# Two SwiGLU feed-forwards around stick-breaking, dilated and cross attention branches

A Trainium2 kernel in raw Bass, and a series of changes to it. Each change is traced through the code, then its result is given.

The kernel runs one layer as a sequence of weight units, each a 128-row block that is loaded into one of two `raw` slots. The scalar engine writes its high part with `split_hi`, the vector engine writes the remainder with `split_lo`, and the tensor engine multiplies both parts out of four `w_hi`/`w_lo` slots into four two-bank pairs of `ps`. The feed-forwards work in groups of two tiles: a `Fori` loop of five turns, two groups per turn, runs `gate_up` for one group and then `down` for the group before it, and `add_down` adds the result into `xT`. Between the feed-forwards come projections with per-head norms, three attention branches, a gated merge and an output projection. Engines are ordered only by counting semaphores, such as `hi_done`, `split_done`, `unit_done` and `down_added`, whose awaited values are computed from unit, tile and group numbers.

## The inputs

The reference program's inputs, by name, type and shape:

~~~text
x: float32 [1, 1024, 1024]
mem: float32 [1, 256, 1024]
rel_bias: float32 [32, 6]
ffn1_norm: float32 [1, 1024]
ffn1_w_gu: float32 [1, 1024, 5632]
ffn1_w_down: float32 [1, 2816, 1024]
mix_norm: float32 [1, 1024]
mem_norm: float32 [1, 1024]
w_in: float32 [1, 1024, 5632]
w_mem_kv: float32 [1, 1024, 512]
dil_q_gain: float32 [1, 64]
dil_k_gain: float32 [1, 64]
x_q_gain: float32 [1, 64]
x_k_gain: float32 [1, 64]
w_br_sb: float32 [1, 384, 1024]
w_br_dil: float32 [1, 128, 1024]
w_br_x: float32 [1, 256, 1024]
w_out: float32 [1, 1024, 1024]
ffn2_norm: float32 [1, 1024]
ffn2_w_gu: float32 [1, 1024, 5632]
ffn2_w_down: float32 [1, 2816, 1024]
~~~

## The kernel

This version passes the check below. Parts that the changes do not touch are left out, as marked.

~~~python
from contextlib import ExitStack
import numpy as np
import concourse.bass as bass
from concourse import mybir
P = 128
D = 1024
S = 1024
DT = D // P
FF = 2816
FT = FF // P
MEM = 256
MB = MEM // P
HD = 64
HS, HDL, HX = 6, 6, 4
NG = 3
EPS = 1e-6
NEG = -1e30
GT = 2
NGRP = FT // GT
NRAW, NW = 2, 4
AHEAD = 2
BODY = 6 * GT
U_MEM = 0
U_FFN1 = U_MEM + 4
FFN_UNITS = 3 * FT
U_SB = U_FFN1 + FFN_UNITS
U_DIL = U_SB + 9
U_QX = U_DIL + 9
U_MERGE = U_QX + 2
U_OUT = U_MERGE + 4 * DT
U_FFN2 = U_OUT + DT
UNITS = U_FFN2 + FFN_UNITS
BR = (HS * HD + 2 * HD + HX * HD) // P
BR_OF = ((0, 3), (3, 4), (4, 6))
STRIP = 15 * P
G2_AT, G0_AT, G1_AT = 0, 8 * P, 10 * P
DIL = ((128, 1), (512, 4), (2048, 16))
TOE = 1152
F32 = mybir.dt.float32
F32R = mybir.dt.float32r
ALU = mybir.AluOpType
ACT = mybir.ActivationFunctionType
AX = mybir.AxisListType
PROJ = [("norm", MEM), ("norm", MEM), ("turn", MEM), ("turn", MEM)]
PROJ += [("copy", S), ("copy", S), ("turn", S)] * 3
PROJ += [("norm", S)] * 6 + [("turn", S)] * 3 + [("norm", S)] * 2
PR_SB, PR_DIL, PR_QX = 4, 13, 22
def count_before(kinds, n):
    return sum(k in kinds for k, _ in PROJ[:n])
def bank_pieces(lo, hi):
    return [(a, b) for a, b in ((lo, min(hi, 512)), (max(lo, 512), hi)) if a < b]
def layer(nc, x, mem, weights, gains, head_gains, rel_bias, consts, onehot, out):
    ctx = ExitStack()
    with ctx:
        base = -(-nc.sbuf_base // 64) * 64
        def at(name, off, shape, dt=F32):
            return nc.alloc_sbuf_tensor_at(name, shape, dt, offset=base + off)
        def sem(name):
            return ctx.enter_context(nc.semaphore(name))
        K = 1024
        XT = 0
        HH, HL = 32 * K, 64 * K
        RAW = 96 * K
        WH, WL = RAW + 4 * K * NRAW, RAW + 4 * K * (NRAW + NW)
        MISC = WL + 4 * K * NW
        AR = MISC + 10 * K
# ... lines 67 to 137 left out
        ps = ctx.enter_context(nc.psum_tensor("ps", [P, 4, 1024], F32))
        x_keep = nc.dram_tensor("x_keep", (P, DT * S), F32, kind="Internal").ap()
        toe_keep = nc.dram_tensor("toe_keep", (2, P, NG * TOE), F32, kind="Internal").ap()
# ... lines 141 to 164 left out
        xa_z, xa_max, xa_sub, xa_exp, xa_sum, xa_rden, xa_prob = (
            sem(f"xa_{n}") for n in ("z", "max", "sub", "exp", "sum", "rden", "prob"))
        xa_turned, xa_pT, xa_pv, xa_o = (sem(f"xa_{n}") for n in ("turned", "pT", "pv", "o"))
        o_hi_done, o_split = sem("o_hi_done"), sem("o_split")
# ... lines 169 to 172 left out
        y_turned, y_ready, y_out = sem("y_turned"), [sem("y_ready0"), sem("y_ready1")], [sem("y_out0"), sem("y_out1")]
        def after(eng, s, value):
            if not isinstance(value, int) or value > 0:
                eng.wait_ge(s, value)
        def at_turn(k, i, step=BODY):
            return k if i is None else step * i + k
        def o_tile(i):
            return o_sb[:, i, :] if i < 3 else o_dil[:, :] if i == 3 else o_x[:, i - 4, :]
        def merged_tile(m):
            return merged[:, m, :] if m < 6 else merged2[:, m - 6, :]
        def v_dil(g):
            return d_v[:, g] if g < 2 else d_v2
        def proj_dest(n):
            if n < 2:
                return mkT[:, n, :]
            if n < 4:
                return mv[:, :, (n - 2) * P:(n - 1) * P]
            if n < PR_DIL:
                return (sb_q[:, :], sb_k[:, :], sb_v[:, :, :])[(n - 4) % 3]
            if n < PR_DIL + 6:
                return d_qk[:, n - PR_DIL, :]
            if n < PR_QX:
                return v_dil(n - PR_DIL - 6)[:, :, :]
            return x_q[:, n - PR_QX, :]
        def proj_gain(n):
            return 3 if n < 2 else 0 if n < PR_DIL + 3 else 1 if n < PR_QX else 2
        def sum_count(s):
            head, i = divmod(s, 8)
            return head * 13 + (1 + 2 * i if i < 7 else 13)
        def ps_flat(lo, hi):
            return ps[:, 0:2, :].rearrange("p a b -> p (a b)")[:, lo:hi]
        def d_chunks(n):
            return sum(-(-len(dilated_plan(i % 8)[1]) // 4) for i in range(n))
# ... lines 206 to 244 left out
        def _(act):
            def split_hi(k, i=None):
                if i is None and k >= UNITS:
                    return
                act.wait_ge(raw_in[k % NRAW], 16 * (at_turn(k // NRAW, i, BODY // NRAW) + 1))
                after(act, unit_done, at_turn(k, i) - NW + 1)
                nc.scalar.activation(w_hi[:, k % NW].rearrange("p a b -> p (a b)"), raw[:, k % NRAW, :],
                                     ACT.Copy).then_inc(hi_done, 1)
            def square(r, k):
                sq, acc, rB, hf = norm_bufs[r // 2]
                if k > 2:
                    act.wait_ge(acc_done, 7 * r + k - 2)
                nc.scalar.activation(sq[:, k % 2, :] if k else acc[:], xT[:, k, :], ACT.Square).then_inc(sq_done, 1)
            def norm(r):
                sq, acc, rB, hf = norm_bufs[r // 2]
                act.wait_ge(ss_done, r + 1)
                nc.scalar.activation(rB[:], ps[:, 0, :], ACT.Ln, bias=eps_d[:, 0:1]).then_inc(ln_done, 1)
                act.wait_ge(ln_done, r + 1)
                nc.scalar.activation(rB[:], rB[:], ACT.Exp, scale=-0.5).then_inc(rstd_done, 1)
                for k in range(DT):
                    act.wait_ge(hf_done, 8 * r + k + 1)
                    nc.scalar.activation(h_hi[:, k, :], hf[:, k % 2, :], ACT.Copy).then_inc(h_hi_done, 1)
            def ffn_tile(k, t, i=None):
                split_hi(k + AHEAD, i)
                act.wait_ge(unit_done, at_turn(k, i) + 1)
                after(act, glu_done, at_turn(t, i, 2 * GT) - 1)
                nc.scalar.activation(silu[:, t % 2, :], ps[:, 0, :], ACT.Silu).then_inc(silu_done, 1)
                split_hi(k + 1 + AHEAD, i)
            def ffn(f, u0):
                t0, u1 = FT * f, u0 + 2 * GT
                for q in range(GT):
                    ffn_tile(u0 + 2 * q, t0 + q)
                with act.Fori(0, (NGRP - 1) // 2) as i:
                    for half in range(2):
                        k = u1 + 3 * GT * half
                        for q in range(GT):
                            ffn_tile(k + 2 * q, t0 + GT * (1 + half) + q, i)
                        for q in range(GT):
                            split_hi(k + 2 * GT + q + AHEAD, i)
                for q in range(GT):
                    split_hi(u0 + FFN_UNITS - GT + q + AHEAD)
            def proj(n, u):
                split_hi(u + AHEAD)
                kind, w = PROJ[n]
                if kind == "norm":
                    i = count_before(("norm",), n)
                    act.wait_ge(pr_copied, n + 1)
                    if i:
                        act.wait_ge(pr_aux, count_before(("norm", "turn"), n))
                    nc.scalar.activation(pr_sq[:, 0:w], proj_dest(n), ACT.Square).then_inc(pr_sq_done, 1)
            def proj_aux(n):
                kind, w = PROJ[n]
                if kind == "norm":
                    i, a = count_before(("norm",), n), count_before(("norm", "turn"), n)
                    act.wait_ge(pr_aux, a + 1)
                    after(act, pr_final, a)
                    nc.scalar.activation(pr_rs[:, 0:w], ps[:, 3, 0:w], ACT.Ln, bias=eps_h[:, 0:1]).then_inc(pr_ln, 1)
                    act.wait_ge(pr_ln, i + 1)
                    nc.scalar.activation(pr_rs[:, 0:w], pr_rs[:, 0:w], ACT.Exp, scale=-0.5).then_inc(pr_rstd, 1)
            def projections(n0, n1, u0):
                for n in range(n0, n1):
                    proj(n, u0 + n - n0)
                    if n > n0:
                        proj_aux(n - 1)
                proj_aux(n1 - 1)
            act.preload_act_table_set("natural_log_exp_and_others")
            act.wait_ge(mem_in, 16)
            for b in range(MB):
                if b:
                    act.wait_ge(m_ss_done, b)
                nc.scalar.activation(m_sq[:], m_nat[:, b, :], ACT.Square, accum_out=m_ss[:, b:b + 1]).then_inc(m_ss_done, 1)
            act.wait_ge(m_ss_done, MB)
            act.wait_ge(consts_ready, 2)
            nc.scalar.activation(m_rs[:], m_ss[:], ACT.Ln, bias=eps_d[:, 0:1]).then_inc(m_rs_done, 1)
            act.wait_ge(m_rs_done, 1)
            nc.scalar.activation(m_rs[:], m_rs[:], ACT.Exp, scale=-0.5).then_inc(m_rs_done, 1)
            act.wait_ge(toe_kept, NG + 1)
            for hh in range(2):
                act.dma_start(toe_keep[hh:hh + 1, :, :], toe[hh:hh + 1, :].unsqueeze(1).to_broadcast([1, P, NG * TOE])
                              ).then_inc(toe_out, 16)
            for k in range(DT):
                act.wait_ge(mT_done, k + 1)
                nc.scalar.activation(mT_hi[:, k, :], mT[:, k, :], ACT.Copy).then_inc(mT_hi_done, 1)
            split_hi(0)
            split_hi(1)
            projections(0, 4, U_MEM)
            act.wait_ge(xT_done, 8)
            for k in range(DT):
                square(0, k)
            norm(0)
            ffn(0, U_FFN1)
            act.preload_act_table_set("natural_log_exp_and_others")
            for k in range(DT):
                act.wait_ge(down_added, DT * (NGRP - 1) + k + 1)
                square(1, k)
            norm(1)
            act.wait_ge(h_ready, 16)
            act.dma_start(x_keep[:, :], xT[:, :, :].rearrange("p k s -> p (k s)")).then_inc(x_kept, 16)
            def sb_explog(s):
                a = (7 - s % 8) * P
                act.wait_ge(sb_z, s + 1)
                after(act, sb_sp_ready, s - 1)
                nc.scalar.activation(sb_l[:, s % 2, a:], ps[:, s % 2, a:], ACT.Abs).then_inc(sb_abs, 1)
                act.wait_ge(sb_abs, s + 1)
                nc.scalar.activation(sb_l[:, s % 2, a:], sb_l[:, s % 2, a:], ACT.Exp, scale=-1.0).then_inc(sb_exp, 1)
                act.wait_ge(sb_exp, s + 1)
                nc.scalar.activation(sb_l[:, s % 2, a:], sb_l[:, s % 2, a:], ACT.Ln, bias=1.0).then_inc(sb_ln, 1)
            def sb_weights(s):
                a = (7 - s % 8) * P
                act.wait_ge(sb_cum, s + 1)
                after(act, sb_av, s - 1)
                nc.scalar.activation(sb_a[:, s % 2, a:], ps[:, s % 2, a:], ACT.Exp).then_inc(sb_a_ready, 1)
            for pair in range(3):
# ... lines 358 to 371 left out
            for n in range(16):
# ... lines 373 to 380 left out
                for c in range(-(-len(blocks) // 4)):
                    w = min(4, len(blocks) - 4 * c) * P
                    act.wait_ge(d_turned, chunks + 1)
                    after(act, d_pv, chunks - 1)
                    nc.scalar.activation(d_pT[:, chunks % 2, 0:w], ps[:, 2, (chunks % 2) * 512:(chunks % 2) * 512 + w],
                                         ACT.Copy).then_inc(d_pT_ready, 1)
# ... lines 387 to 399 left out
            for m in range(DT):
                u = U_MERGE + 4 * m
                for b in range(3):
                    split_hi(u + b + AHEAD)
                    act.wait_ge(unit_done, u + b + 1)
                    if b:
                        after(act, gated_sum, 2 * (m - 1) + b)
                    else:
                        after(act, gated, 3 * (m - 1) + 1)
                    nc.scalar.activation(gate[:, b, :], ps[:, b, :], ACT.Sigmoid).then_inc(gate_done, 1)
                split_hi(u + 3 + AHEAD)
            act.wait_ge(gated_sum, 16)
            act.dma_start(x_back[:, :, :].rearrange("p k s -> p (k s)"), x_keep[:, :]).then_inc(x_back_in, 16)
            for m in range(DT):
                nc.scalar.activation(h_hi[:, m, :], merged_tile(m), ACT.Copy).then_inc(mg_hi_done, 1)
            act.preload_act_table_set("natural_log_exp_and_others")
            for m in range(DT):
                split_hi(U_OUT + m + AHEAD)
                act.wait_ge(x_added, m + 1)
                square(2, m)
            norm(2)
            ffn(1, U_FFN2)
            for b in range(0, 8, 2):
                act.wait_ge(y_turned, b + 1)
                after(act, y_out[0], 16 * (b // 2))
                nc.scalar.activation(y_nat[:, 0, :], ps[:, 0, :], ACT.Copy).then_inc(y_ready[0], 1)
        def d_out(dve, n):
            hh, b = divmod(n, 8)
            dve.wait_ge(d_pv, d_chunks(n + 1))
            nc.vector.tensor_copy(o_dil[hh * HD:hh * HD + HD, b * P:(b + 1) * P],
                                  ps[hh * HD:hh * HD + HD, 3, (n % 2) * 512:(n % 2) * 512 + P]).then_inc(d_o, 1)
        @block.vector
        def _(dve):
            def split_lo(k, i=None):
                if i is None and k >= UNITS:
                    return
                dve.wait_ge(hi_done, at_turn(k, i) + 1)
                nc.vector.tensor_tensor(w_lo[:, k % NW].rearrange("p a b -> p (a b)"), raw[:, k % NRAW, :],
                                        w_hi[:, k % NW].rearrange("p a b -> p (a b)").bitcast(F32),
                                        ALU.subtract).then_inc(split_done, 1)
            def square_sum(r, k):
                sq, acc, rB, hf = norm_bufs[r // 2]
                dve.wait_ge(sq_done, 8 * r + k + 1)
                if k > 1:
                    dve.wait_ge(acc_done, 7 * r + k - 1)
                nc.vector.tensor_tensor(acc[:], acc[:], sq[:, k % 2, :], ALU.add).then_inc(acc_done, 1)
            def norm_rest(r, gain):
                sq, acc, rB, hf = norm_bufs[r // 2]
                dve.wait_ge(rstd_done, r + 1)
                for k in range(DT + 1):
                    if k < DT:
                        if k > 1:
                            dve.wait_ge(h_ready, 8 * r + k - 1)
                        nc.vector.scalar_tensor_tensor(out=hf[:, k % 2, :], in0=xT[:, k, :], scalar=g32[:, gain, k:k + 1],
                                                       in1=rB[:], op0=ALU.mult, op1=ALU.mult).then_inc(hf_done, 1)
                    if k:
                        dve.wait_ge(h_hi_done, 8 * r + k)
                        nc.vector.tensor_tensor(h_lo[:, k - 1, :], hf[:, (k - 1) % 2, :],
                                                h_hi[:, k - 1, :].bitcast(F32), ALU.subtract).then_inc(h_ready, 1)
            def glu_tile(k, t, slot, i=None):
                split_lo(k - 1 + AHEAD, i)
                split_lo(k + AHEAD, i)
                count = at_turn(t, i, 2 * GT)
                dve.wait_ge(unit_done, at_turn(k, i) + 1)
                dve.wait_ge(silu_done, count + 1)
                after(dve, a_ready, count - 1)
                nc.vector.scalar_tensor_tensor(out=glu[:, t % 2, :], in0=silu[:, t % 2, :], scalar=0.5, in1=ps[:, 1, :],
                                               op0=ALU.mult, op1=ALU.mult).then_inc(glu_done, 1)
                dve.wait_ge(glu_done, count + 1)
                nc.vector.tensor_copy(a_hi[:, slot, :], glu[:, t % 2, :]).then_inc(a_hi_done, 1)
                dve.wait_ge(a_hi_done, count + 1)
                nc.vector.tensor_tensor(a_lo[:, slot, :], glu[:, t % 2, :], a_hi[:, slot, :].bitcast(F32),
                                        ALU.subtract).then_inc(a_ready, 1)
            def add_down(g, k, i=None, finish=None):
                for m in range(DT):
                    if m in (2, 4):
                        split_lo(k + m // 2 - 2 + AHEAD, i)
                    if m < DT - 1:
                        dve.wait_ge(down_done, at_turn((DT - 1) * g + m + 1, i, 2 * (DT - 1)))
                    else:
                        dve.wait_ge(unit_done, at_turn(k + 1, i))
                    nc.vector.tensor_tensor(xT[:, m, :], xT[:, m, :], ps[:, 2 + m % 2, :], ALU.add).then_inc(down_added, 1)
                    if finish:
                        finish(m)
            def ffn(f, u0, finish=None):
                t0, g0, u1 = FT * f, NGRP * f, u0 + 2 * GT
                for q in range(GT):
                    glu_tile(u0 + 2 * q + 1, t0 + q, q)
                with dve.Fori(0, (NGRP - 1) // 2) as i:
                    for half in range(2):
                        k = u1 + 3 * GT * half
                        for q in range(GT):
                            glu_tile(k + 2 * q + 1, t0 + GT * (1 + half) + q, GT * (1 - half) + q, i)
                        add_down(g0 + half, k + 3 * GT - 1, i)
                add_down(g0 + NGRP - 1, u0 + FFN_UNITS - 1, None, finish)
            def proj(n, u):
                split_lo(u + AHEAD)
                kind, w = PROJ[n]
                dve.wait_ge(unit_done, u + 1)
                if kind == "turn":
                    after(dve, pr_aux, count_before(("norm", "turn"), n))
                    nc.vector.tensor_copy(pr_vT[:, 0:w], ps[:, n % 2, 0:w]).then_inc(pr_copied, 1)
                elif kind == "copy" and (n - PR_SB) % 3 == 0:
                    nc.vector.tensor_scalar(proj_dest(n), ps[:, n % 2, :], HD ** -0.5, None, ALU.mult).then_inc(pr_copied, 1)
                else:
                    nc.vector.tensor_copy(proj_dest(n), ps[:, n % 2, 0:w]).then_inc(pr_copied, 1)
            def proj_aux(n):
                kind, w = PROJ[n]
                i, a = count_before(("norm",), n), count_before(("norm", "turn"), n)
                if kind == "norm":
                    dve.wait_ge(pr_rstd, i + 1)
                    c = proj_gain(n)
                    nc.vector.scalar_tensor_tensor(out=proj_dest(n), in0=proj_dest(n), scalar=hg[:, c:c + 1],
                                                   in1=pr_rs[:, 0:w], op0=ALU.mult, op1=ALU.mult).then_inc(pr_final, 1)
                elif kind == "turn":
                    dve.wait_ge(pr_aux, a + 1)
                    nc.vector.tensor_copy(proj_dest(n), ps[:, 2, 0:w].rearrange("p (b c) -> p b c", c=P)).then_inc(pr_final, 1)
            def projections(n0, n1, u0):
                for n in range(n0, n1):
                    proj(n, u0 + n - n0)
                    if n > n0:
                        proj_aux(n - 1)
                proj_aux(n1 - 1)
# ... lines 523 to 545 left out
            for k in range(DT):
                dve.wait_ge(mT_hi_done, k + 1)
                nc.vector.tensor_tensor(mT_lo[:, k, :], mT[:, k, :], mT_hi[:, k, :].bitcast(F32),
                                        ALU.subtract).then_inc(mT_split, 1)
            split_lo(0)
            split_lo(1)
            projections(0, 4, U_MEM)
            for b in range(8):
                dve.wait_ge(x_turned, b + 1)
                nc.vector.tensor_copy(xT[:, :, b * P:(b + 1) * P], ps[:, b % 2, :].rearrange("p (k s) -> p k s", s=P)
                                      ).then_inc(xT_done, 1)
            for k in range(1, DT):
                square_sum(0, k)
            norm_rest(0, 0)
            dve.wait_ge(toe_out, 32)
            ffn(0, U_FFN1, lambda m: square_sum(1, m - 1) if m > 1 else None)
            square_sum(1, DT - 1)
            norm_rest(1, 1)
            def sb_softplus(s):
                a = (7 - s % 8) * P
                dve.wait_ge(sb_ln, s + 1)
                if s >= 2:
                    dve.wait_ge(sb_cum, s - 1)
                    dve.wait_ge(sb_sum_ready, sum_count(s - 2))
                nc.vector.scalar_tensor_tensor(out=sb_sp[:, s % 2, a:], in0=ps[:, s % 2, a:], scalar=0.0,
                                               in1=sb_l[:, s % 2, a:], op0=ALU.max, op1=ALU.add).then_inc(sb_soft, 1)
                dve.wait_ge(sb_soft, s + 1)
                nc.vector.tensor_tensor(sb_sp[:, s % 2, a:a + P], sb_sp[:, s % 2, a:a + P], causal,
                                        ALU.mult).then_inc(sb_sp_ready, 1)
            def sb_out(head):
                r = (head % 2) * HD
                dve.wait_ge(sb_av, 8 * head + 8)
                nc.vector.tensor_copy(o_sb[r:r + HD, head // 2, :], ps[r:r + HD, 2, :]).then_inc(sb_o, 1)
# ... lines 579 to 591 left out
            for n in range(16):
# ... lines 593 to 600 left out
                if len(segs) == 1:
                    nc.vector.tensor_tensor_reduce(d_p[:, n % 2, lo:hi], ps_flat(lo, hi), bias[:, hh, lo:hi], 1.0, -3e38,
                                                   ALU.add, ALU.max, b_max[:, 0:1]).then_inc(d_biased, 1)
                else:
                    for c, d in segs:
                        nc.vector.tensor_tensor(d_p[:, n % 2, c:d], ps_flat(c, d), bias[:, hh, c:d], ALU.add).then_inc(d_gap, 1)
                    nc.vector.memset(d_p[:, n % 2, segs[0][1]:segs[1][0]], NEG).then_inc(d_gap, 1)
                    gap_done += 3
                    dve.wait_ge(d_gap, gap_done)
                    nc.vector.tensor_reduce(b_max[:, 0:1], d_p[:, n % 2, lo:hi], AX.X, ALU.max).then_inc(d_biased, 1)
                dve.wait_ge(d_biased, n + 1)
                nc.vector.tensor_scalar(b_nmax[:], b_max[:], -1.0, None, ALU.mult).then_inc(d_negmax, 1)
                dve.wait_ge(d_exp, n + 1)
                after(dve, d_prob, n)
                nc.vector.reciprocal(b_rden[:], b_den[:]).then_inc(d_rden, 1)
                dve.wait_ge(d_rden, n + 1)
# ... lines 617 to 622 left out
            for n in range(8):
# ... lines 624 to 626 left out
                dve.wait_ge(xa_z, n + 1)
                after(dve, xa_prob, n)
                nc.vector.tensor_reduce(x_max[:], z, AX.X, ALU.max).then_inc(xa_max, 1)
                dve.wait_ge(xa_max, n + 1)
                if n:
# ... lines 632 to 648 left out
            for m in range(DT):
                u = U_MERGE + 4 * m
                for q in range(4):
                    split_lo(u + q + AHEAD)
                for b in range(3):
                    pair = (3, 0, 1)[b]
                    dve.wait_ge(gate_done, 3 * m + b + 1)
                    if b < 2:
                        dve.wait_ge(br_done, 2 * m + b + 1)
                    else:
                        dve.wait_ge(unit_done, u + 4)
                    to = merged_tile(m) if b == 0 else gate[:, b, :]
                    nc.vector.tensor_tensor(to, gate[:, b, :], ps[:, pair, :], ALU.mult).then_inc(gated, 1)
                for b in range(1, 3):
                    dve.wait_ge(gated, 3 * m + 3)
                    if b == 2:
                        dve.wait_ge(gated_sum, 2 * m + 1)
                    nc.vector.tensor_tensor(merged_tile(m), merged_tile(m), gate[:, b, :], ALU.add).then_inc(gated_sum, 1)
            for m in range(DT):
                dve.wait_ge(mg_hi_done, m + 1)
                nc.vector.tensor_tensor(h_lo[:, m, :], merged_tile(m), h_hi[:, m, :].bitcast(F32),
                                        ALU.subtract).then_inc(mg_split, 1)
            dve.wait_ge(x_back_in, 16)
            dve.wait_ge(mg_split, DT)
            for m in range(DT):
                split_lo(U_OUT + m + AHEAD)
                dve.wait_ge(unit_done, U_OUT + m + 1)
                nc.vector.tensor_tensor(xT[:, m, :], x_back[:, m, :], ps[:, 2 + m % 2, :], ALU.add).then_inc(x_added, 1)
                if m > 1:
                    square_sum(2, m - 1)
            square_sum(2, DT - 1)
            norm_rest(2, 2)
            ffn(1, U_FFN2)
            for b in range(1, 8, 2):
                dve.wait_ge(y_turned, b + 1)
                after(dve, y_out[1], 16 * (b // 2))
                nc.vector.tensor_copy(y_nat[:, 1, :], ps[:, 1, :]).then_inc(y_ready[1], 1)
        @block.tensor
        def _(pe):
            def mm(o, a, b, start, stop):
                return pe.matmul(o, a, b, start=start, stop=stop, skip_group_check=True)
            def product(pair, slot, hi, lo, width, tiles=DT, w0=0, there=None):
                halves = [(c, min(c + 512, width)) for c in range(0, width, 512)]
                for k in range(tiles):
                    if there:
                        there(k)
                    first, final = k == 0, k == tiles - 1
                    for c, d in halves:
                        mm(ps[:, pair, c:d], w_hi[:, slot, w0 + k, :], hi(k)[:, c:d], first, False)
                        mm(ps[:, pair, c:d], w_hi[:, slot, w0 + k, :], lo(k)[:, c:d], False, False)
                    for c, d in halves:
                        last = mm(ps[:, pair, c:d], w_lo[:, slot, w0 + k, :], hi(k)[:, c:d], False, final)
                return last
            def hh(k):
                return h_hi[:, k, :]
            def hl(k):
                return h_lo[:, k, :]
            def gate_up(k, t, i=None, there=None):
                for part in range(2):
                    pe.wait_ge(split_done, at_turn(k, i) + part + 1)
                    after(pe, (silu_done, glu_done)[part], at_turn(t, i, 2 * GT))
                    product(part, (k + part) % NW, hh, hl, S, there=there if part == 0 else None).then_inc(unit_done, 1)
            def down(g, k, slot, i=None):
                pe.wait_ge(split_done, at_turn(k, i) + GT)
                pe.wait_ge(a_ready, at_turn(GT * g, i, 2 * GT) + GT)
                for m in range(DT):
                    pair = 2 + m % 2
                    if m >= 2 or i is None:
                        pe.wait_ge(down_added, at_turn(DT * g, i, 2 * DT) + m - 1)
                    for q in range(GT):
                        s = (k + q) % NW
                        for c in (0, 512):
                            mm(ps[:, pair, c:c + 512], w_hi[:, s, m, :], a_hi[:, slot + q, c:c + 512], q == 0, False)
                            mm(ps[:, pair, c:c + 512], w_hi[:, s, m, :], a_lo[:, slot + q, c:c + 512], False, False)
                        for c in (0, 512):
                            last = mm(ps[:, pair, c:c + 512], w_lo[:, s, m, :], a_hi[:, slot + q, c:c + 512], False, q == GT - 1)
                    if m < DT - 1:
                        last.then_inc(down_done, 1)
                    else:
                        last.then_inc(unit_done, GT)
            def ffn(f, u0, r):
                t0, g0, u1 = FT * f, NGRP * f, u0 + 2 * GT
                gate_up(u0, t0, there=lambda k: pe.wait_ge(h_ready, 8 * r + k + 1))
                for q in range(1, GT):
                    gate_up(u0 + 2 * q, t0 + q)
                with pe.Fori(0, (NGRP - 1) // 2) as i:
                    for half in range(2):
                        k = u1 + 3 * GT * half
                        for q in range(GT):
                            gate_up(k + 2 * q, t0 + GT * (1 + half) + q, i)
                        down(g0 + half, k + 2 * GT, GT * half, i)
                down(g0 + NGRP - 1, u0 + FFN_UNITS - GT, 0)
            def norm_sum(r):
                acc = norm_bufs[r // 2][1]
                pe.wait_ge(acc_done, 7 * r + 7)
                for c in (0, 512):
                    last = mm(ps[:, 0, c:c + 512], ones, acc[:, c:c + 512], True, True)
                last.then_inc(ss_done, 1)
            def proj(n, u, hi, lo, there=None):
                kind, w = PROJ[n]
                pe.wait_ge(split_done, u + 1)
                if n >= 2:
                    pe.wait_ge(pr_copied, n - 1)
                product(n % 2, u % NW, hi, lo, w, there=there).then_inc(unit_done, 1)
            def proj_aux(n):
                kind, w = PROJ[n]
                i, a = count_before(("norm",), n), count_before(("norm", "turn"), n)
                if kind == "norm":
                    pe.wait_ge(pr_sq_done, i + 1)
                    after(pe, pr_final, a)
                    for c in range(0, w, 512):
                        d = min(w, c + 512)
                        last = mm(ps[:, 3, c:d], head_ones, pr_sq[:, c:d], True, True)
                    last.then_inc(pr_aux, 1)
                elif kind == "turn":
                    pe.wait_ge(pr_copied, n + 1)
                    after(pe, pr_final, a)
                    for b in range(w // P):
                        last = pe.transpose(ps[:, 2, b * P:(b + 1) * P], pr_vT[:, b * P:(b + 1) * P], ident)
                    last.then_inc(pr_aux, 1)
            def projections(n0, n1, u0, hi, lo, there=None):
                for n in range(n0, n1):
                    proj(n, u0 + n - n0, hi, lo, there if n == n0 else None)
                    if n > n0:
                        proj_aux(n - 1)
                proj_aux(n1 - 1)
# ... lines 775 to 792 left out
            pe.wait_ge(mT_done, DT)
            projections(0, 4, U_MEM, lambda k: mT_hi[:, k, :], lambda k: mT_lo[:, k, :],
                        there=lambda k: pe.wait_ge(mT_split, k + 1))
            pe.wait_ge(pr_copied, 4)
            pe.wait_ge(pr_final, 4)
            for b in range(8):
# ... lines 799 to 804 left out
            norm_sum(0)
            ffn(0, U_FFN1, 0)
            norm_sum(1)
            def sb_scores(s):
                head, j = s // 8, 7 - s % 8
                r = (head % 2) * HD
                after(pe, sb_a_ready, s - 1)
                for c, d in bank_pieces(j * P, S):
                    last = mm(ps[:, s % 2, c:d], sb_k[r:r + HD, j * P:(j + 1) * P], sb_q[r:r + HD, c:d], True, False)
                last.then_inc(sb_z, 1)
            def sb_cumulate(s):
                j = 7 - s % 8
                pe.wait_ge(sb_sp_ready, s + 1)
                if j < 7:
                    pe.wait_ge(sb_sum_ready, sum_count(s - 1))
                for c, d in bank_pieces(j * P, S):
                    mm(ps[:, s % 2, c:d], neg_tri, sb_sp[:, s % 2, c:d], False, False)
                for c, d in bank_pieces((j + 1) * P, S):
                    mm(ps[:, s % 2, c:d], neg_ones, sb_sum[:, s % 2, c:d], False, False)
                mm(ps[:, s % 2, j * P:(j + 1) * P], ident, neg_mask, False, True).then_inc(sb_cum, 1)
            def sb_values(s):
                head, j = s // 8, 7 - s % 8
                r = (head % 2) * HD
                pe.wait_ge(sb_a_ready, s + 1)
                if j == 7:
                    after(pe, sb_o, head)
                for c, d in bank_pieces(j * P, S):
                    last = mm(ps[r:r + HD, 2, c:d], sb_v[:, j, r:r + HD], sb_a[:, s % 2, c:d], j == 7 or (j == 3 and c < 512), j == 0)
                last.then_inc(sb_av, 1)
            for pair in range(3):
                there = (lambda k: pe.wait_ge(h_ready, 8 + k + 1)) if pair == 0 else None
                after(pe, sb_o, 2 * pair)
                projections(PR_SB + 3 * pair, PR_SB + 3 * pair + 3, U_SB + 3 * pair, hh, hl, there)
                pe.wait_ge(pr_copied, PR_SB + 3 * pair + 3)
                pe.wait_ge(pr_final, count_before(("norm", "turn"), PR_SB + 3 * pair + 3))
                s0 = 16 * pair
                sb_scores(s0)
# ... lines 842 to 849 left out
            projections(PR_DIL, PR_QX, U_DIL, hh, hl)
            pe.wait_ge(pr_copied, PR_QX)
            pe.wait_ge(pr_final, count_before(("norm", "turn"), PR_QX))
            def d_scores(n):
                head, b = divmod(n, 8)
                r = head * HD
                after(pe, d_biased, n)
                q = lambda g: d_qk[r:r + HD, g, b * P:(b + 1) * P]
                kk = lambda g, c, d: d_qk[r:r + HD, 3 + g, c:d]
                a = (7 - b) * P
                for c, d in bank_pieces(a, 1024):
                    mm(ps_flat(c, d), q(2), kk(2, c - a, d - a), True, True)
                lo = max(b - 1, 0)
                mm(ps_flat(G0_AT + (lo - b + 1) * P, G0_AT + 2 * P), q(0), kk(0, lo * P, (b + 1) * P), True, True)
                for i in range(min(b, 4) + 1):
                    last = mm(ps_flat(G1_AT + i * P, G1_AT + (i + 1) * P), q(1), kk(1, (b - i) * P, (b - i + 1) * P), True, True)
                last.then_inc(d_z, 1)
            def d_values(n):
# ... lines 868 to 873 left out
                for c in range(nch + 1):
                    if c < nch:
                        ch = chunk0 + c
                        after(pe, d_pT_ready, ch - 1)
                        for i, (at_, _, _) in enumerate(blocks[4 * c:4 * c + 4]):
                            col = (ch % 2) * 512 + i * P
# ... lines 880 to 896 left out
            projections(PR_QX, PR_QX + 2, U_QX, hh, hl)
            pe.wait_ge(pr_copied, PR_QX + 2)
            pe.wait_ge(pr_final, count_before(("norm", "turn"), PR_QX + 2))
            for n in range(8):
                h, half = divmod(n, 2)
# ... lines 902 to 919 left out
            for m in range(DT):
                u = U_MERGE + 4 * m
                for b in range(3):
# ... lines 923 to 925 left out
                    if m and b == 2:
                        pe.wait_ge(gate_done, 3 * m)
                    product(b, (u + b) % NW, hh, hl, S).then_inc(unit_done, 1)
                pe.wait_ge(split_done, u + 4)
                if m == 0:
                    pe.wait_ge(o_split, BR)
                for b in range(3):
# ... lines 933 to 937 left out
                    product((3, 0, 1)[b], (u + 3) % NW, lambda k: oM_hi[:, k0 + k, :], lambda k: oM_lo[:, k0 + k, :], S,
                            tiles=k1 - k0, w0=k0).then_inc(br_done if b < 2 else unit_done, 1)
            for m in range(DT):
                u = U_OUT + m
                pe.wait_ge(split_done, u + 1)
                if m >= 2:
                    pe.wait_ge(x_added, m - 1)
                product(2 + m % 2, u % NW, hh, hl, S, there=(lambda k: pe.wait_ge(mg_split, k + 1)) if m == 0 else None
                        ).then_inc(unit_done, 1)
            norm_sum(2)
            ffn(1, U_FFN2, 2)
            pe.wait_ge(down_added, 16 * NGRP)
            for b in range(8):
                after(pe, y_ready[b % 2], b // 2)
# ... lines 952 to 954 left out
def dilated_plan(b):
    g2 = [((7 - b + k) * P, 2, k) for k in range(b + 1)]
    g0 = [(G0_AT + (k - b + 1) * P, 0, k) for k in range(max(b - 1, 0), b + 1)]
    g1 = [(G1_AT + i * P, 1, b - i) for i in range(min(b, 4) + 1)]
    end = G1_AT + (min(b, 4) + 1) * P
    segs = [((7 - b) * P, end)] if b else [(7 * P, 8 * P), (9 * P, end)]
    return segs, g2 + g0 + g1
def dilated_windows():
    back = TOE - 1 - P
    return ([(2, G2_AT, 8 * P, back - 7 * P), (0, G0_AT, 2 * P, back - P)]
            + [(1, G1_AT + i * P, P, back - i * P) for i in range(5)])
def t5_bucket(dist):
    exact, last, farthest = 16, 31, 2048
    if dist < exact:
        return dist
    f = np.float32
    large = exact + int(f(np.log(f(dist) / f(exact))) / f(np.log(farthest / exact)) * f(exact))
    return min(large, last)
def bias_onehot():
    t = np.zeros((33, NG, TOE), np.float32)
    for g, (w, d) in enumerate(DIL):
        for x in range(TOE):
            dist = S - 1 - x
            ok = 0 <= dist <= w and dist % d == 0
            t[t5_bucket(dist) if ok else 32, g, x] = 1.0
    return t.reshape(33, NG * TOE)
def constants():
    i, j = np.arange(P)[:, None], np.arange(P)[None, :]
    one = np.ones((P, P))
    tiles = [i == j, -1.0 * (i >= j), -one, one, i // HD == j // HD, i < j, NEG * (i >= j)]
    return np.ascontiguousarray(np.stack([np.asarray(t, np.float32) for t in tiles], axis=1))
def column_units(w, tiles):
    n = w.shape[0] // P
    return [w[:, c * P:(c + 1) * P].reshape(n, P, P).transpose(1, 0, 2).reshape(P, n * P) for c in tiles]
def swiglu_units(w_gu, w_down):
    def gu(g):
        return column_units(w_gu, [c for t in range(GT * g, GT * g + GT) for c in (t, FT + t)])
    def down(g):
        return [w_down[f * P:(f + 1) * P] for f in range(GT * g, GT * g + GT)]
    units = gu(0)
    for g in range(1, NGRP):
        units += gu(g) + down(g - 1)
    return units + down(NGRP - 1)
def weight_units(w_mem_kv, f1_gu, f1_down, w_in, w_br, w_out, f2_gu, f2_down):
    units = column_units(w_mem_kv, range(4)) + swiglu_units(f1_gu, f1_down)
    units += column_units(w_in, [q + 3 * i for q in range(3) for i in range(3)])
    units += column_units(w_in, range(9, 20))
    for m in range(DT):
        units += column_units(w_in, [20 + b * DT + m for b in range(3)])
        units += [np.pad(column_units(w_br, [m])[0], ((0, 0), (0, (DT - BR) * P)))]
    units += column_units(w_out, range(DT)) + swiglu_units(f2_gu, f2_down)
    return np.ascontiguousarray(np.stack(units))
_ORDER = ["x", "mem", "weights", "gains", "head_gains", "rel_bias", "consts", "onehot"]
def kernel(**inputs):
# ... lines 1009 to 1012 left out
    arrays = {
# ... lines 1014 to 1018 left out
        "head_gains": np.stack([np.tile(a[n][0], 2) for n in ("dil_q_gain", "dil_k_gain", "x_q_gain", "x_k_gain")], axis=1),
# ... lines 1020 to 1025 left out
    args = [nc.dram_tensor(f"in_{n}", arrays[f"in_{n}"].shape, F32, kind="ExternalInput").ap() for n in _ORDER]
    out = nc.dram_tensor("out_0", (S, D), F32, kind="ExternalOutput").ap()
# ... lines 1028 to 1031 left out
~~~

## The check

Each version is built for the chip and then run in the instruction-level simulator with its race detector on. The run must end, and the outputs must be finite and agree with the reference within bounds. A version can fail by a data race (a PSUM bank conflict among them), a semaphore race, a deadlock, NaN or inf, wrong values, a read of memory that it has not written, or a refusal by the build. The simulator fills memory that was never written with NaN and refuses most reads of bytes that still belong to an earlier tile.

## Change 1, to the kernel above

~~~diff
--- before.py
+++ after.py
@@ -307,7 +307,6 @@
                     if n > n0:
                         proj_aux(n - 1)
                 proj_aux(n1 - 1)
-            act.preload_act_table_set("natural_log_exp_and_others")
             act.wait_ge(mem_in, 16)
             for b in range(MB):
                 if b:
@@ -412,7 +411,6 @@
             act.dma_start(x_back[:, :, :].rearrange("p k s -> p (k s)"), x_keep[:, :]).then_inc(x_back_in, 16)
             for m in range(DT):
                 nc.scalar.activation(h_hi[:, m, :], merged_tile(m), ACT.Copy).then_inc(mg_hi_done, 1)
-            act.preload_act_table_set("natural_log_exp_and_others")
             for m in range(DT):
                 split_hi(U_OUT + m + AHEAD)
                 act.wait_ge(x_added, m + 1)
@@ -472,8 +470,6 @@
                                         ALU.subtract).then_inc(a_ready, 1)
             def add_down(g, k, i=None, finish=None):
                 for m in range(DT):
-                    if m in (2, 4):
-                        split_lo(k + m // 2 - 2 + AHEAD, i)
                     if m < DT - 1:
                         dve.wait_ge(down_done, at_turn((DT - 1) * g + m + 1, i, 2 * (DT - 1)))
                     else:
@@ -490,7 +486,11 @@
                         k = u1 + 3 * GT * half
                         for q in range(GT):
                             glu_tile(k + 2 * q + 1, t0 + GT * (1 + half) + q, GT * (1 - half) + q, i)
+                        for q in range(GT):
+                            split_lo(k + 2 * GT + q + AHEAD, i)
                         add_down(g0 + half, k + 3 * GT - 1, i)
+                for q in range(GT):
+                    split_lo(u0 + FFN_UNITS - GT + q + AHEAD)
                 add_down(g0 + NGRP - 1, u0 + FFN_UNITS - 1, None, finish)
             def proj(n, u):
                 split_lo(u + AHEAD)
@@ -713,8 +713,7 @@
                 pe.wait_ge(a_ready, at_turn(GT * g, i, 2 * GT) + GT)
                 for m in range(DT):
                     pair = 2 + m % 2
-                    if m >= 2 or i is None:
-                        pe.wait_ge(down_added, at_turn(DT * g, i, 2 * DT) + m - 1)
+                    after(pe, down_added, at_turn(DT * g, i, 2 * DT) + max(m - 1, 0))
                     for q in range(GT):
                         s = (k + q) % NW
                         for c in (0, 512):
~~~

The change drops two activation-table preloads, moves two `split_lo` calls from inside `add_down` to before it, and makes every pass of `down` wait on `down_added`. Two things are to be checked: whether each unit is still split once and in order, without waiting on adds that now follow, and whether `down` waits for a `down_added` count that `add_down` can reach and that frees `ps` pairs 2 and 3.

With `k` = 8 in the first body, `glu_tile` splits units 10 to 13, the moved calls split 14 and 15, and the next half starts at 16. After the first loop they name 70 and 71; after the second, 196 and 197, which return at `k >= UNITS`. `split_hi` of 14 and 15 needs `unit_done` 11 and 12, and the preceding `glu_tile` has already waited for 12. For 70 and 71 it needs 67 and 68, and the loop's last add waited for 68. Each unit is split once, in order, without a later add.

At `m` 0 and 1, `down` of group `g` waits for 8 · `g` adds. All belong to earlier groups, whose matmuls stand ahead on the tensor queue. After a feed-forward's first group, the last readers of pairs 2 and 3 are adds 8 · `g` - 1 and 8 · `g`. From `m` 2 the count 8 · `g` + `m` - 1 covers add `m - 2`, the pair's previous reader.

The Trainium skill, "ScalarE: Activation LUTs", states that the compiler back end puts a table load before every activation needing one, so the dropped preloads change no value.

Verdict: it passes the check.

Result: the version passed the check.

## Change 2, on top of change 1

~~~diff
--- before.py
+++ after.py
@@ -332,7 +332,6 @@
                 square(0, k)
             norm(0)
             ffn(0, U_FFN1)
-            act.preload_act_table_set("natural_log_exp_and_others")
             for k in range(DT):
                 act.wait_ge(down_added, DT * (NGRP - 1) + k + 1)
                 square(1, k)
@@ -674,9 +673,8 @@
                 split_lo(U_OUT + m + AHEAD)
                 dve.wait_ge(unit_done, U_OUT + m + 1)
                 nc.vector.tensor_tensor(xT[:, m, :], x_back[:, m, :], ps[:, 2 + m % 2, :], ALU.add).then_inc(x_added, 1)
-                if m > 1:
-                    square_sum(2, m - 1)
-            square_sum(2, DT - 1)
+                if m:
+                    square_sum(2, m)
             norm_rest(2, 2)
             ffn(1, U_FFN2)
             for b in range(1, 8, 2):
@@ -748,6 +746,8 @@
                 pe.wait_ge(split_done, u + 1)
                 if n >= 2:
                     pe.wait_ge(pr_copied, n - 1)
+                    if PROJ[n - 2][0] == "norm":
+                        pe.wait_ge(pr_sq_done, count_before(("norm",), n - 1))
                 product(n % 2, u % NW, hi, lo, w, there=there).then_inc(unit_done, 1)
             def proj_aux(n):
                 kind, w = PROJ[n]
~~~

The change drops a table preload, runs `square_sum(2, m)` straight after the add for the same `m`, and adds a `pr_sq_done` wait to the tensor engine's `proj`. Two things are to be checked: whether `square(2, m)` can finish while the vector engine waits in `square_sum(2, m)`, and whether the awaited `pr_sq_done` count is reachable without that `proj` or anything after it.

In round `m` the vector engine first calls `split_lo(U_OUT + m + AHEAD)`, which waits for `hi_done` to count that unit, so the scalar engine has already passed `split_hi` of the same round. The add then raises `x_added` to `m + 1`, the scalar engine's next wait. Above `m` 2, `square(2, m)` also needs `acc_done` 14 + `m` - 2, raised by `square_sum(2, m - 2)` two rounds earlier. The square therefore runs, `sq_done` reaches 16 + `m` + 1, and `square_sum(2, m)` goes on. Calls 1 to 7 bring `acc_done` to 21, the value in `norm_sum(2)`.

On the tensor queue `proj_aux(n - 2)` is issued before `proj(n)`. For a norm it already waits for `pr_sq_done` at `i + 1`, which equals `count_before(("norm",), n - 1)`; for `n` = 2 both are 1. The added wait is met on arrival and holds back nothing that the square needs.

The dropped preload settles no value, because the build puts a table load before each activation that needs one.

Verdict: it passes the check.

Result: the version passed the check.

## Change 3, to the kernel above

~~~diff
--- before.py
+++ after.py
@@ -558,8 +558,7 @@
                 square_sum(0, k)
             norm_rest(0, 0)
             dve.wait_ge(toe_out, 32)
-            ffn(0, U_FFN1, lambda m: square_sum(1, m - 1) if m > 1 else None)
-            square_sum(1, DT - 1)
+            ffn(0, U_FFN1, lambda m: square_sum(1, m) if m else None)
             norm_rest(1, 1)
             def sb_softplus(s):
                 a = (7 - s % 8) * P
@@ -713,8 +712,7 @@
                 pe.wait_ge(a_ready, at_turn(GT * g, i, 2 * GT) + GT)
                 for m in range(DT):
                     pair = 2 + m % 2
-                    if m >= 2 or i is None:
-                        pe.wait_ge(down_added, at_turn(DT * g, i, 2 * DT) + m - 1)
+                    after(pe, down_added, at_turn(DT * g, i, 2 * DT) + max(m - 1, 0))
                     for q in range(GT):
                         s = (k + q) % NW
                         for c in (0, 512):
~~~

The change runs `square_sum(1, m)` in the same `add_down` step as the add for `m`, and makes every pass of `down` wait on `down_added`. Two things are to be checked: whether `square(1, m)` can complete before the `split_lo` calls that now follow the wait on `sq_done`, and whether the `down_added` count awaited for `m` below 2 is always reached without the matmuls it holds back.

In the last `add_down` of the first feed-forward `k` is 69, so its `split_lo` calls name unit 70 at `m` 2 and 71 at `m` 4. `square_sum(1, m)` waits for `sq_done` 8 + `m` + 1, starting at `m` 1. Before `square(1, 0)` the scalar engine runs `split_hi` of 70 and 71. These need `unit_done` 67 and 68, which the loop's last add already awaited, and raw slots whose units 68 and 69 were split in that same `add_down`. `split_lo(70)` is not needed. `square(1, m)` then waits for `down_added` 80 + `m` + 1, raised by the add just made, and above `m` 2 for `acc_done` 7 + `m` - 2, raised by `square_sum(1, m - 2)`. It completes.

At `m` 0 and 1, `down` of group `g` waits for 8 · `g` adds: 0 for the first group, 80 for group 10, 88 when the second feed-forward starts. All belong to earlier groups. Their `add_down` calls need `down_done`, `unit_done` and splits fed by matmuls ahead of this `down` on the tensor queue and, in group 10, the squares traced above, so the count is reached.

Verdict: it passes the check.

Result: the version passed the check.

## Change 4, on top of change 1

~~~diff
--- before.py
+++ after.py
@@ -332,7 +332,6 @@
                 square(0, k)
             norm(0)
             ffn(0, U_FFN1)
-            act.preload_act_table_set("natural_log_exp_and_others")
             for k in range(DT):
                 act.wait_ge(down_added, DT * (NGRP - 1) + k + 1)
                 square(1, k)
@@ -713,7 +712,8 @@
                 pe.wait_ge(a_ready, at_turn(GT * g, i, 2 * GT) + GT)
                 for m in range(DT):
                     pair = 2 + m % 2
-                    after(pe, down_added, at_turn(DT * g, i, 2 * DT) + max(m - 1, 0))
+                    if m >= 2:
+                        pe.wait_ge(down_added, at_turn(DT * g, i, 2 * DT) + m - 1)
                     for q in range(GT):
                         s = (k + q) % NW
                         for c in (0, 512):
~~~

The change drops a table preload and makes `down` wait on `down_added` only for `m` of 2 and above, both inside the `Fori` loop and after it. Two things are to be checked: whether the scalar engine still has the right table for `square(1, k)` and `norm(1)`, and whether each `down`, the last included, starts on `ps` pairs 2 and 3 only after the previous group's adds have read them.

After `ffn(0, U_FFN1)` the scalar engine goes from `ACT.Silu` to Square, Ln and Exp. The build puts a table load before every activation that needs one, so the tables are right.

Inside the loop, `down` of group `g` follows the `gate_up` calls of group `g` + 1. The second of these waits for a `glu_done` that the vector engine, a strict FIFO, raises behind `add_down` of group `g` - 1, so both pairs have been read.

The `down` after the loop, group 10, follows `down` of group 9 with no `gate_up` between them. It waits for `split_done` 70 and `a_ready` 22, both raised ahead of `add_down` of group 9. The previous `down` ended behind `down_added` 78, which is group 9's adds 0 to 5. Pass `m` 0 may then write `ps[:, 2, :]` while add 6, number 79, still has to read it. Pass 1 stands the same way to add 7 on pair 3, one step later. The Trainium skill, "PSUM — Partial Sum Buffer", makes such a write and read of one bank and quadrant a collision.

Verdict: it fails with a data race.

Result: the version failed with a data race.

~~~text
PsumBankConflict: PSUM bank conflict (core 0): DVE READ(ps) and the earlier PE WRITE(ps) both use PSUM bank 4, partitions 0-31, and nothing orders them: the earlier instruction is PE instruction #3272 and engine DVE is only synchronized with PE instructions through #3253. Two engines may not access one 2048-byte PSUM bank within the same 32-partition quadrant at the same time, reads included and whether or not their bytes overlap (here partitions 0-127 on PE and 0-127 on DVE): the bank is one single-ported RAM per partition and the hardware does not arbitrate. On trn2 the NEFF runs to completion and NRT reports TRAINIUM_NC_ERROR_TYPE_PSUM_COLLISION (NRT_EXEC_COMPLETED_WITH_ERR, code 1004), a colliding read can return corrupted data and a colliding Activation or DVE write is mostly dropped; measured for every pairing of a PE write, an Activation read or write and a DVE read or write in one block, clean across quadrants and across banks. Order the two with a semaphore wait, or put them on different banks. (neuron-cc's scheduler fences such pairs, in a pass concourse does not run; Tile serializes the accesses to each PSUM bank.)
[cut]
~~~

## Change 5, on top of change 1

~~~diff
--- before.py
+++ after.py
@@ -288,10 +288,10 @@
                 kind, w = PROJ[n]
                 if kind == "norm":
                     i = count_before(("norm",), n)
-                    act.wait_ge(pr_copied, n + 1)
+                    act.wait_ge(unit_done, u + 1)
                     if i:
                         act.wait_ge(pr_aux, count_before(("norm", "turn"), n))
-                    nc.scalar.activation(pr_sq[:, 0:w], proj_dest(n), ACT.Square).then_inc(pr_sq_done, 1)
+                    nc.scalar.activation(pr_sq[:, 0:w], ps[:, n % 2, 0:w], ACT.Square).then_inc(pr_sq_done, 1)
             def proj_aux(n):
                 kind, w = PROJ[n]
                 if kind == "norm":
@@ -332,7 +332,6 @@
                 square(0, k)
             norm(0)
             ffn(0, U_FFN1)
-            act.preload_act_table_set("natural_log_exp_and_others")
             for k in range(DT):
                 act.wait_ge(down_added, DT * (NGRP - 1) + k + 1)
                 square(1, k)
~~~

The change makes the scalar engine square a projection from `ps` after `unit_done`, instead of from `proj_dest` after `pr_copied`, and drops a table preload. Two things are to be checked: whether the tensor engine rewrites `ps[:, n % 2]` only after that square has read it, and whether semaphores still order the vector engine's copy into `proj_dest(n)` before `proj_aux` reads and rewrites it.

On the tensor queue `proj_aux(n - 2)` is issued before `proj(n)`, and for a norm it waits for `pr_sq_done` at `i + 1`. The pair is rewritten only after that square, so the first place holds.

The vector engine's `proj_aux(n)` waits for `pr_rstd`, which follows `pr_aux` and `pr_sq_done`. The square no longer waits for `pr_copied`, so at `n` = 0, where no `pr_final` is awaited, this chain no longer carries the copy into `proj_dest(n)`, and that semaphore order is lost. The copy itself meets a fault earlier.

For `n` = 0 the unit is 0 and `i` is 0. The scalar engine's square waits for `unit_done` 1, and so does the vector engine's copy. One increment releases both. Each reads `ps[:, 0, 0:256]`, the first half of bank 0 on all 128 partitions, and neither waits for the other. The Trainium skill, "PSUM — Partial Sum Buffer", counts a ScalarE read against a VectorE read of one bank and quadrant as a collision, and colliding readers mostly get wrong data.

Verdict: it fails with a data race.

Result: the version failed with a data race.

~~~text
PsumBankConflict: PSUM bank conflict (core 0): DVE READ(ps) and the earlier Activation READ(ps) both use PSUM bank 0, partitions 0-31, and nothing orders them: the earlier instruction is Activation instruction #18 and engine DVE is only synchronized with Activation instructions through #17. Two engines may not access one 2048-byte PSUM bank within the same 32-partition quadrant at the same time, reads included and whether or not their bytes overlap (here partitions 0-127 on Activation and 0-127 on DVE): the bank is one single-ported RAM per partition and the hardware does not arbitrate. On trn2 the NEFF runs to completion and NRT reports TRAINIUM_NC_ERROR_TYPE_PSUM_COLLISION (NRT_EXEC_COMPLETED_WITH_ERR, code 1004), a colliding read can return corrupted data and a colliding Activation or DVE write is mostly dropped; measured for every pairing of a PE write, an Activation read or write and a DVE read or write in one block, clean across quadrants and across banks. Order the two with a semaphore wait, or put them on different banks. (neuron-cc's scheduler fences such pairs, in a pass concourse does not run; Tile serializes the accesses to each PSUM bank.)
[cut]
~~~
